# A change to a kernel

A Trainium2 kernel in raw Bass. Each change is traced through the code before it is run; then its result is given, and at the end why.

## The inputs

From the reference program:

~~~python
D_MODEL = 1024
BATCH = 1
SEQ = 256
DEPTH = 2
DEC_BATCH = 8
DEC_SEQ = 1
PAST_LEN = 2048
PAGE_SIZE = 128
A_HEADS = 6
A_NOPE = 64
A_ROPE = 32
A_VDIM = 64
Q_LORA = 256
KV_LORA = 128
ATTN_QBLOCK = 128
B_HEADS = 6
B_HDIM = 64
DIL_PATTERNS = ((128, 1), (512, 4), (2048, 16))
B_MAX_WINDOW = 2048
C_CH = 256
C_WIDTH = 31
A_WIDTH = A_HEADS * A_VDIM
B_WIDTH = B_HEADS * B_HDIM
MIX_WIDTH = A_WIDTH + B_WIDTH + C_CH
IN_COLS = Q_LORA + KV_LORA + A_ROPE + 3 * B_WIDTH + 2 * C_CH
PEER_HEADS = 8
N_KEYS = 128
N_EXPERTS = N_KEYS * N_KEYS
PEER_KDIM = 256
PEER_TOPK = 16
PEER_BLOCK = 128
ROPE_THETA = 10000.0
EPS = 1e-6
NEG_INF = -1e30
kernel_name = "hymba_mla_dilated_conformer_peer_step"
~~~

The reference program's inputs, by name, type and shape:

~~~text
x_prompt: float32 [1, 256, 1024]
x_sample: float32 [8, 1, 1024]
cache_kv_latent: float32 [2, 160, 128, 128]
cache_k_rope: float32 [2, 160, 128, 32]
state_win_k: float32 [2, 8, 2048, 6, 64]
state_win_v: float32 [2, 8, 2048, 6, 64]
state_conv: float32 [2, 8, 30, 256]
page_table: int32 [8, 16]
norm_mix: float32 [2, 1024]
w_in: float32 [2, 1024, 2080]
q_norm: float32 [2, 256]
w_uq: float32 [2, 256, 576]
kv_norm: float32 [2, 128]
w_ukv: float32 [2, 128, 768]
conv_w: float32 [2, 31, 256]
conv_b: float32 [2, 256]
conv_ln_g: float32 [2, 256]
conv_ln_b: float32 [2, 256]
w_out: float32 [2, 1024, 1024]
norm_ffn: float32 [2, 1024]
peer_wq: float32 [2, 1024, 2048]
peer_subkeys: float32 [2, 8, 2, 128, 128]
peer_u: float32 [2, 16384, 1024]
peer_v: float32 [2, 16384, 1024]
norm_final: float32 [1024]
~~~

## The kernel

This version passes the check below. Parts that the changes do not touch are left out, as marked.

~~~python
from contextlib import ExitStack
import numpy as np
import concourse.bass as bass
from concourse import mybir
F32 = mybir.dt.float32
F32R = mybir.dt.float32r
I32 = mybir.dt.int32
U32 = mybir.dt.uint32
ALU = mybir.AluOpType
ACT = mybir.ActivationFunctionType
AX = mybir.AxisListType.X
P = 128
D = 1024
KD = D // P
SEQ, NB = 256, 8
# ... lines 16 to 20 left out
NH = 6
HP = NH // 2
NOPE, ROPE, LAT = 64, 32, 128
HD = 64
# ... lines 25 to 29 left out
UQ = NH * (NOPE + ROPE)
SA, SB = float((NOPE + ROPE) ** -0.5), float(HD ** -0.5)
PH, NK, TOPK = 8, 128, 16
NSUB = 2 * PH
EPS = 1e-6
NEG = -1e30
DIL = (1, 4, 16)
UN = 4
JH = NK // 2
GG = 4
NGRP = SEQ // GG
# ... lines 41 to 47 stand in the diff
    jobs += [(("z", c, t), "A") for c in range(5) for t in range(3)]
    jobs += [(("cqT", 0), "A"), (("cqT", 1), "A"), (("ckvT",), "A"), (("krT",), "A"), (("ukT",), "A")]
    jobs += [(("q", t, n), "A") for t in range(3) for n in range(2)]
    jobs += [(("qbT", g), "V") for g in range(HP)] + [(("kbT", g), "V") for g in range(HP)]
    jobs += [(("qnT", g), "A") for g in range(HP)] + [(("qrT", g), "A") for g in range(2)] + [(("qrS",), "A")]
    jobs += [(("qlT", h), "V") for h in range(NH)]
    jobs += [(("va", t), "A") for t in range(2)]
    jobs += [(("cw",), "A"), (("sc", 0), "A"), (("sc", 1), "A"), (("gT", 0), "V"), (("gT", 1), "V")]
    jobs += [(("ext",), "V")]
# ... lines 57 to 78 stand in the diff
            jobs += [(("owT",), "V"), (("wT",), "V")]
        if s == WINDOW_STEP[2] + 3:
            jobs += [(("olT",), "V")]
    jobs += [(("mT", g), "A") for g in range(2 * HP)]
    jobs += [(("os",), "V")]
    jobs += [(("yt", t), "A") for t in range(3)]
    jobs += [(("ycT", c), "V") for c in range(2)]
    jobs += [(("xo", c, t), "VVA"[t]) for c in range(2) for t in range(3)]
    jobs += [(("fT", k), "VA"[k % 2]) for k in range(KD)]
    jobs += [(("skT", g), "A") for g in range(4)]
    for g in range(4):
        jobs += [(("pq", n), "A") for n in range(4 * g, 4 * g + 4)]
        if g:
            jobs += [(("s", t, g - 1), "A") for t in (2, 0, 1)]
    jobs += [(("s", t, 3), "A") for t in (2, 0, 1)]
    jobs += [(("slot", 0), "A"), (("pT",), "A"), (("pr",), "V"), (("slot", 1), "A")]
    jobs += [(("hB", 0), "A"), (("hB", 1), "A"), (("gy",), "A")]
    return jobs
JOBS = job_plan()
NUM = {name: n for n, (name, _) in enumerate(JOBS)}
# ... lines 99 to 101 left out
READ = {}
for _n, (_name, _who) in enumerate(JOBS):
    READ[_name] = (_who, sum(w == _who for _, w in JOBS[:_n + 1]))
def program(nc, A, C, outs):
    (y_p, y_s, lat_p, kr_p, wk_p, wv_p, cv_p, lat_s, kr_s, wk_s, wv_s, cv_s) = outs
    with ExitStack() as ctx:
# ... lines 108 to 110 left out
        def sem(name):
            s = ctx.enter_context(nc.semaphore(name))
            layer_sems.append(s)
            return s
        X = sb("X", [P, 3, D])
# ... lines 116 to 122 left out
        nmx = sb("nmx", [P, 2 * NH, 2])
# ... lines 124 to 140 left out
        big = sb("big", [P, BIG + TAIL])
        O_HT, O_HP, O_SLOT = 8192, 8192 + KD * T, 8192 + KD * T + 4096
        with nc.sbuf_tensor("region", [P, O_SLOT + 3 * T], F32) as region:
# ... lines 144 to 183 left out
        kvg = cut(LAT)
        past = cut(4 * NPG * LAT).rearrange("p (b g c) -> p b g c", b=4, g=NPG)
# ... lines 186 to 189 left out
        cbias = cut(384)
        mbias = cut(384)
        prob = slotT[:, :, :].rearrange("p s t -> p (s t)")[:, 0:768].rearrange("p (s c) -> p s c", s=2)
# ... lines 193 to 215 left out
        rT = cut(512).rearrange("p (g k) -> p g k", g=4)
        PPs = cut(2 * 512).rearrange("p (s c k) -> p s c k", s=2, c=4)
# ... lines 218 to 224 left out
        cT = region[:, O_HT:O_HT + 2048].rearrange("p (g k) -> p g k", g=4)
# ... lines 226 to 231 left out
        olr = dead[:, 0:NB * LAT].rearrange("p (b c) -> p b c", b=NB)
        owS = Pm[:, 0:384]
        owS2 = PPs.rearrange("p s c k -> p (s c k)")[:, 0:384]
# ... lines 235 to 281 left out
        product = sem("product")
        moved_v = sem("moved_by_vector")
        moved_a = sem("moved_by_scalar")
# ... lines 285 to 302 left out
        nmx_ready = sem("negmax_ready")
# ... lines 304 to 376 left out
        def wait_moved(eng, *name):
            who, n = READ[name]
            eng.wait_ge(moved[who], n)
        def bank(*name):
            return ps[:, BANK[NUM[name]]]
        def arrive(eng, *name):
            eng.wait_ge(product, NUM[name] + 1)
# ... lines 384 to 396 left out
        WCH = ([("w_in", c0, n) for c0, n in ZCH] + [("w_out", 512 * c, 512) for c in range(2)]
# ... lines 398 to 405 left out
        def _(sp):
# ... lines 407 to 411 left out
            with nc.allow_non_contiguous_dma(reason="page numbers to the partitions that load them, 4 KB once"):
                for g in range(P // 8):
                    sp.dma_start(pages[8 * g:8 * g + 8, :],
                                 A["page_table"].rearrange("b g -> g b")[g:g + 1, :].to_broadcast([8, NB])).then_inc(consts_ld, 16)
            for t, (t0, n) in enumerate(TOK[:2]):
                sp.dma_start(X[:, t, :], A["x_prompt"][0, t0:t0 + n, :]).then_inc(consts_ld, 16)
            sp.dma_start(X[0:NB, 2, :], A["x_sample"].rearrange("b s d -> (b s) d")).then_inc(consts_ld, 16)
            sp.wait_ge(consts_ld, 16 * 24)
            with sp.Fori(0, DEPTH) as l:
                def load_w(n):
                    if n in (5, 6):
                        sp.wait_ge(product, NUM["ol", 2 * n - 5] + 1)
                    elif n >= 2:
                        sp.wait_ge(product, W_LAST[n - 2])
                    name, c0, k = WCH[n]
# ... lines 427 to 440 left out
                sp.dma_start(kvg, A["kv_norm"][bass.ds(l, 1)].to_broadcast([P, LAT])).then_inc(small_ld, 16)
# ... lines 442 to 457 left out
                def load_vw(b):
                    if b >= 2:
                        sp.wait_ge(product, NUM["ol", (1152 * (b - 1) - 1) // 2048] + 1)
# ... lines 461 to 482 left out
                sp.wait_ge(product, W_LAST[6])
# ... lines 484 to 491 left out
                sp.wait_ge(product, W_LAST[9])
# ... lines 493 to 520 left out
            sp.dma_start(gfin, A["norm_final"].rearrange("(o d) -> o d", o=1).to_broadcast([P, D])).then_inc(f_gld, 16)
# ... lines 522 to 527 left out
        def _(pool):
            pool.memset(ones[:, :], 1.0)
            pool.memset(stat[:, :], 1.0).then_inc(ones_set, 1)
            with pool.Fori(0, DEPTH) as l:
# ... lines 532 to 537 left out
                def load_past(b, name, done):
                    row = bass.IndirectOffsetOnAxis(ap=pidx[:, b:b + 1].bitcast(U32), axis=0)
                    dst = past_of[b] if name == "cache_kv_latent" else pastr[:, b % 4]
                    pool.indirect_dma_start(dst.rearrange("p g c -> p (g c)"), None,
                                            A[name].rearrange("l n (s t) c -> (l n s) (t c)", s=8), row).then_inc(done, 16)
# ... lines 543 to 556 left out
                put(O(lat_s, l)[:, 0, :], z[0:NB, 2, CKV:CKV + LAT])
                put(O(kr_s, l)[:, 0, :], z[0:NB, 2, KR:KR + ROPE])
                pool.wait_ge(product, W_LAST[4])
# ... lines 560 to 575 left out
                wait_moved(pool, "rT", 3)
# ... lines 577 to 589 left out
                def gather(name, b, done):
                    row = bass.IndirectOffsetOnAxis(ap=eidx[:, b:b + 1].bitcast(U32), axis=0)
                    pool.indirect_dma_start(gath[b % 2], None, A[name].rearrange("l e d -> (l e) d"), row).then_inc(done, 16)
# ... lines 593 to 606 left out
        def _(pe):
            def begin(*name):
                n = NUM[name]
# ... lines 610 to 612 left out
            def turn(*name, parts):
                o = begin(*name)
                for src, rows, cols, c0 in parts:
                    mm = pe.transpose(o[0:cols, c0:c0 + rows], src, ident[0:rows, 0:rows])
                mm.then_inc(product, 1)
            def dense(name, parts, n_out, cols, conv=False):
# ... lines 619 to 623 left out
                mm.then_inc(product, 1)
            def dense_few(name, parts, n_out, cols):
# ... lines 626 to 631 left out
                mm.then_inc(product, 1)
            def tokens(src, c0, n=128):
                return [(src[0:m, t, c0:c0 + n], m, n, t0) for t, (t0, m) in enumerate(TOK)]
            pe.wait_ge(consts_ld, 16 * 24)
            pe.wait_ge(ones_set, 1)
            with pe.Fori(0, DEPTH) as l:
# ... lines 638 to 642 left out
                for c, (c0, n) in enumerate(ZCH):
# ... lines 644 to 685 left out
                def scores(u):
                    o = begin("S", u)
                    h = u % NH
                    for i, c0 in ((0, 0), (1, 128)):
                        K = 128 * (i + 1)
                        qs = slice(128 * i, 128 * i + 128)
                        if u < NH:
                            r0 = 32 * (h % 4)
                            pe.matmul(o[:, c0:c0 + K], qlT[:, h, qs], ckvT[:, 0:K], start=True, stop=False)
                            mm = pe.matmul(o[:, c0:c0 + K], qrT[r0:r0 + 32, h // 4, qs], krT[r0:r0 + 32, 0:K], start=False, stop=True)
                        else:
                            r0 = 64 * (h % 2)
                            mm = pe.matmul(o[:, c0:c0 + K], qbT[r0:r0 + 64, h // 2, qs], kbT[r0:r0 + 64, h // 2, 0:K], start=True, stop=True)
                    mm.then_inc(product, 1)
                def turn_probs(u):
# ... lines 701 to 704 left out
                    turn("PT", u, parts=[(prob[:, u % 2, 128 * i:128 * i + 128], 128, 128, 128 * i) for i in range(3)])
                def mix_values(u):
# ... lines 707 to 712 left out
                    pe.matmul(o[:, 64:128], pt[:, 256:384], v[1], start=False, stop=True).then_inc(product, 1)
                def turn_past(b):
                    if b == 0:
                        pe.wait_ge(past_ld, l * (16 * NB) + 16 * NB)
                    if b == 4:
                        pe.wait_ge(pastb_ld, l * (16 * 4) + 16 * 4)
                    for g in range(4):
                        turn("cT", b, g, parts=[(past_of[b][:, 4 * g + i, :], 128, 128, 128 * i) for i in range(4)])
                    if b == 4:
                        pe.wait_ge(pastr_ld, l * (16 * 4) + 16 * 4)
                    turn("rT", b, parts=[(pastr[:, b % 4, 4 * g:4 * g + 4, :].rearrange("p g c -> p (g c)"), 128, 128, 128 * g) for g in range(4)])
                def score_past(b):
                    wait_moved(pe, "rT", b)
                    o = begin("SC", b)
                    for g in range(4):
                        pe.matmul(o[32 * g:32 * g + 32, :], qlS[:, b, :], cT[:, g, :], start=True, stop=False, skip_group_check=True)
                    for i in range(4):
                        for g in range(4):
                            mm = pe.matmul(o[32 * g:32 * g + NH, 128 * i:128 * i + 128], qrB[:, b, i, :], rT[:, g, :],
                                           start=False, stop=True, skip_group_check=True)
                    mm.then_inc(product, 1)
                def turn_past_probs(b):
                    pe.wait_ge(lexp_ready, b + 1)
                    turn("PP", b, parts=[(Pm[:, 128 * i:128 * i + 128], 128, 128, 128 * i) for i in range(4)])
                def mix_past(b):
                    wait_moved(pe, "PP", b)
                    o = begin("ol", b)
                    for i in range(4):
                        for g in range(4):
                            mm = pe.matmul(o[32 * g:32 * g + 32, 0:LAT], PPs[:, b % 2, i, 32 * g:32 * g + 32], past_of[b][:, 4 * g + i, :],
                                           start=(i == 0), stop=(i == 3), skip_group_check=True)
                    mm.then_inc(product, 1)
                def mix_window(n):
# ... lines 746 to 752 left out
                                pe.wait_ge(vw_ld[b], 48)
                            val = z[0:NB, 2, VB:VB + 384] if d == 3 else vw_of[b][:, d, :]
                            pe.matmul(o[32 * g:32 * g + NH, 0:384], STw[0:rows, b, d, :], val, start=False, stop=False, skip_group_check=True)
                        for g in range(4):
                            mm = pe.matmul(o[32 * g:32 * g + NH, 384:386], STw[0:rows, 4 * n + g, d, :], ones[0:rows, 0:2],
                                           start=False, stop=(d == 3), skip_group_check=True)
                    mm.then_inc(product, 1)
                pe.wait_ge(spread_set, 1)
                o = begin("ext")
                pe.matmul(o[0:NB, 0:48], ckvT[:, SEQ:T], qlS[:, :, 0:NH], start=True, stop=False)
                pe.matmul(o[0:NB, 0:48], krT[0:32, SEQ:T], qrB[0:32, :, 0, :], start=False, stop=True).then_inc(product, 1)
# ... lines 764 to 790 stand in the diff
                        mix_window(0)
                        mix_window(1)
                    if s == WINDOW_STEP[2] + 2:
                        wait_moved(pe, "ow", 1)
                        o = begin("owT")
                        for h in range(NH):
                            r0 = 64 * (h % 2)
                            for n, src in enumerate((owS, owS2)):
                                c0 = NB * (h // 2) + 4 * n
                                mm = pe.matmul(o[r0:r0 + 64, c0:c0 + 4], src[:, 64 * h:64 * h + 64],
                                               ident.rearrange("p (g h) -> p h g", g=4)[:, h, :], start=True, stop=True, skip_group_check=True)
                        mm.then_inc(product, 1)
                        pe.wait_ge(wout_ready, 1)
# ... lines 804 to 809 stand in the diff
                            mm = pe.matmul(o[:, NH * b:NH * b + NH], olr[:, b, :], wsel[:, b, :], start=False, stop=True, skip_group_check=True)
                        mm.then_inc(product, 1)
                wait_moved(pe, "O", 2 * NH - 1)
                for g in range(2 * HP):
                    turn("mT", g, parts=[(oAB[:, t, 128 * g:128 * g + 128], 128, 128, 128 * t) for t in range(2)])
                wait_moved(pe, "olT")
                o = begin("os")
                for h in range(NH):
                    r0 = 64 * (h % 2)
                    mm = pe.matmul(o[r0:r0 + 64, NB * (h // 2):NB * (h // 2) + NB], wuv[:, HD * h:HD * h + HD], olT[:, :, h],
                                   start=True, stop=True, skip_group_check=True)
                mm.then_inc(product, 1)
# ... lines 822 to 845 left out
                for g in range(5):
# ... lines 847 to 851 left out
                    if g:
                        wait_moved(pe, "pq", 4 * g - 1)
                        for t in (2, 0, 1):
# ... lines 855 to 859 left out
                            mm.then_inc(product, 1)
# ... lines 861 to 926 left out
                for j in range(NK):
                    y_of(j)
                    if j == HB_TILE:
# ... lines 930 to 932 left out
                        for half in range(2):
# ... lines 934 to 937 left out
                            mm.then_inc(product, 1)
                    b = (j - GY_TILE) // STEP
                    if 0 <= b < NB and b % 2 and j == GY_TILE + STEP * b:
# ... lines 941 to 950 left out
                        mm.then_inc(product if b == NB - 1 else gy_used, 1)
                pe.wait_ge(product, len(JOBS))
                layer_end(pe, 0)
        @block.scalar
        def _(act):
            def read(*name):
                who, n = READ[name]
                seen[0] += 1
                assert who == "A" and n == seen[0], name
                return arrive(act, *name)
# ... lines 961 to 963 left out
            with act.Fori(0, DEPTH) as l:
# ... lines 965 to 970 left out
                for k in range(1, KD, 2):
                    o = read("hT", k)
                    act.activation(hT[:, k, :], o[:, 0:T], ACT.Copy, scale=g_mix[:, k:k + 1]).then_inc(moved_a, 1)
                act.wait_ge(small_ld, 16 * 9)
                act.wait_ge(pad_set, 2)
                for c, (c0, n) in enumerate(ZCH):
                    for t, (t0, m) in enumerate(TOK):
                        o = read("z", c, t)
                        if t == 2:
                            for g in range(4):
                                cols = slice(n // 4 * g, n // 4 * (g + 1))
                                dst = z[0:m, t, c0 + n // 4 * g:c0 + n // 4 * (g + 1)]
                                if c == 4 and g >= 2:
                                    e = act.activation(dst, o[32 * g:32 * g + m, cols], ACT.Sigmoid)
                                else:
                                    e = act.copy(dst, o[32 * g:32 * g + m, cols])
                            e.then_inc(moved_a, 1)
                        elif c < 4:
                            act.copy(z[0:m, t, c0:c0 + n], o[0:m, 0:n]).then_inc(moved_a, 1)
                        else:
                            act.copy(z[0:m, t, GA:GA + CC], o[0:m, 0:CC])
                            act.activation(z[0:m, t, GB:GB + CC], o[0:m, CC:2 * CC], ACT.Sigmoid).then_inc(moved_a, 1)
                    if c == 1:
                        roots((4,), slice(3, 9))
                for k in range(2):
                    o = read("cqT", k)
                    act.activation(cqT[:, k, :], o[:, 0:T], ACT.Copy, scale=g_q[:, k:k + 1]).then_inc(moved_a, 1)
                o = read("ckvT")
                act.copy(ckvT, o[:, 0:T]).then_inc(moved_a, 1)
                o = read("krT")
                act.copy(krT, o[:, 0:T]).then_inc(moved_a, 1)
                o = read("ukT")
                act.copy(ukT.rearrange("p g c -> p (g c)"), o[:, 0:384]).then_inc(moved_a, 1)
                for t, (t0, m) in enumerate(TOK):
                    for n in range(2):
# ... lines 1006 to 1009 left out
                        act.copy(qn, oh[:, :, 0:NOPE])
                        act.copy(qr, oh[:, :, NOPE:]).then_inc(moved_a, 1)
                for g in range(HP):
                    o = read("qnT", g)
                    act.copy(qnT[:, g, :], o[:, 0:T]).then_inc(moved_a, 1)
                o = read("qrT", 0)
                act.copy(qrT[:, 0, :], o[:, 0:T]).then_inc(moved_a, 1)
                o = read("qrT", 1)
                act.copy(qrT[0:64, 1, :], o[0:64, 0:T]).then_inc(moved_a, 1)
                o = read("qrS")
                for i in range(4):
                    e = act.copy(qrB[32 * i:32 * i + 32, :, i, :], o[32 * i:32 * i + 32, 0:48].rearrange("p (h b) -> p b h", h=NH))
                e.then_inc(moved_a, 1)
                for t in range(2):
                    o = read("va", t)
                    act.copy(va[:, t, :], o[:, 0:384]).then_inc(moved_a, 1)
                o = read("cw")
                act.copy(cwT.rearrange("p c j -> p (c j)"), o[:, 0:2 * CW]).then_inc(moved_a, 1)
                for c in range(2):
# ... lines 1029 to 1041 stand in the diff
                        for i, c0 in ((0, 0), (1, 128)):
                            pr_ = prob[:, s % 2, c0:c0 + 128 * (i + 1)]
                            e = act.activation(pr_, pr_, ACT.Exp, bias=nmx[:, s, i:i + 1], scale=SA if s < NH else SB,
                                               accum_out=den[:, s, i:i + 1] if s < NH else None)
                        e.then_inc(exp_ready, 1)
# ... lines 1047 to 1054 stand in the diff
                            act.wait_ge(product, NUM["PP", b - 1] + 1)
# ... lines 1056 to 1072 stand in the diff
                        for n, dst in enumerate((owS, owS2)):
                            o = read("ow", n)
                            act.wait_ge(wden_ready, n + 1)
                            act.activation(dst, o[:, 0:384], ACT.Copy, scale=rdw[:, n:n + 1]).then_inc(moved_a, 1)
                for g in range(2 * HP):
                    o = read("mT", g)
                    act.copy(mixT[:, g, 0:SEQ], o[:, 0:SEQ]).then_inc(moved_a, 1)
                for t, (t0, m) in enumerate(TOK):
                    o = read("yt", t)
                    act.copy(yt[0:m, t, :], o[0:m, 0:CC]).then_inc(moved_a, 1)
                roots((5,), slice(9, 12))
# ... lines 1084 to 1086 left out
                for c in range(2):
                    o = read("xo", c, 2)
                    for g in range(4):
                        e = act.copy(xoS[:, 512 * c + 128 * g:512 * c + 128 * g + 128], o[32 * g:32 * g + NB, 128 * g:128 * g + 128])
                    e.then_inc(moved_a, 1)
                roots((8,), slice(0, 3))
                for k in range(1, KD, 2):
                    o = read("fT", k)
                    act.activation(hT[:, k, :], o[:, 0:T], ACT.Copy, scale=g_ffn[:, k:k + 1]).then_inc(moved_a, 1)
                for g in range(4):
                    o = read("skT", g)
                    act.copy(skT[:, 4 * g:4 * g + 4, :].rearrange("p n c -> p (n c)"), o[:, 0:512]).then_inc(moved_a, 1)
                wait_moved(act, "fT", KD - 2)
                wait_moved(act, "fT", KD - 1)
                act.copy(hS, hT[:, :, SEQ:T])
                act.copy(hp[0], hT[:, :, 0:SEQ]).then_inc(h_high, 1)
                for g in range(5):
                    if g < 4:
                        for n in range(4 * g, 4 * g + 4):
                            o = read("pq", n)
                            act.copy(pqT[:, n, :], o[:, 0:T]).then_inc(moved_a, 1)
                    if g:
                        for t in (2, 0, 1):
                            t0, m = TOK[t]
                            o = read("s", t, g - 1)
                            act.copy(sc[0:m, t, 4 * g - 4:4 * g, :].rearrange("p n c -> p (n c)"), o[0:m, 0:512]).then_inc(moved_a, 1)
                def slots(t):
                    t0, m = TOK[t]
                    o = read("slot", t)
                    act.copy(slotT[:, :, t0:t0 + m], o[:, 0:384].rearrange("p (s c) -> p s c", s=3)[:, :, 0:m]).then_inc(moved_a, 1)
                def turned_high(j):
                    for half in range(2):
                        act.wait_ge(turned, 2 * j + half + 1)
                        act.copy(uT[j % 2][0][:, 512 * half:512 * half + 512], ps[:, 2 * (j % 2) + half, :]).then_inc(uT_high, 1)
# ... lines 1121 to 1132 left out
                for j in range(NK):
# ... lines 1134 to 1150 left out
                    if j == PT_TILE:
                        o = read("pT")
                        act.copy(pselT, o[0:TOPK, 0:3 * 64]).then_inc(moved_a, 1)
                    if j in SLOT_TILE.values():
# ... lines 1155 to 1157 left out
                        act.copy(slotT[:, :, t0:t0 + m], o[:, 0:384].rearrange("p (s c) -> p s c", s=3)[:, :, 0:m]).then_inc(moved_a, 1)
# ... lines 1159 to 1161 left out
                    if j >= JH:
                        g = j - JH
                        act.wait_ge(g_prod, g + 1)
                        if g < NGRP - 1:
                            act.copy(G[:, 1, GG * g:GG * g + GG, g + 1:JH],
# ... lines 1167 to 1169 left out
                def v_parts(j):
                    act.wait_ge(row_ld[j % UN], 16 * (NK // UN + j // UN + 1))
                    for half in range(2):
# ... lines 1173 to 1175 left out
                        act.copy(vp[j % 2][0][:, h], rows_t[j % UN][:, h]).then_inc(v_high, 1)
                def w_parts(j):
                    if j >= UN:
                        act.wait_ge(y_prod, 2 * (j - UN) + 2)
                    act.copy(wp[j % UN][0], G[:, j // JH, :, j % JH]).then_inc(w_high, 1)
# ... lines 1181 to 1186 left out
                for j in range(NK):
# ... lines 1188 to 1190 left out
                    if j == HB_TILE:
                        for half in range(2):
                            o = read("hB", half)
                            act.copy(hB[:, 512 * half:512 * half + 512], o[:, 0:512]).then_inc(moved_a, 1)
# ... lines 1195 to 1197 left out
                    if j == GY_TILE + STEP * NB:
                        o = read("gy")
                        for g in range(4):
                            e = act.copy(gyS[:, g, :], o[32 * g:32 * g + NB, 0:512])
                        e.then_inc(moved_a, 1)
# ... lines 1203 to 1208 left out
        def _(dve):
            steps, seen, last_tap = [0], [0], [0, 0]
            def step(ins):
                steps[0] += 1
                ins.then_inc(vstep, 1)
                return steps[0]
            def settle():
                dve.wait_ge(vstep, steps[0])
            def read(*name):
                who, n = READ[name]
                seen[0] += 1
                assert who == "V" and n == seen[0], name
                return arrive(dve, *name)
            def squares(dst, done):
                for t, (t0, m) in enumerate(TOK):
                    dve.tensor_tensor_reduce(dst[0:m, t, :], X[0:m, t, :], X[0:m, t, :], 1.0 / D, EPS, ALU.mult, ALU.add,
                                             stat[0:m, t:t + 1]).then_inc(done, 1)
            def rotate(x1, x2, cos, sin, ta, tb):
# ... lines 1227 to 1233 left out
                return dve.tensor_tensor(x2, x2, ta, ALU.add)
# ... lines 1235 to 1237 left out
            dve.tensor_reduce(hsel[:, 0:32], ident.rearrange("p (g h) -> p h g", g=4), AX, ALU.add).then_inc(hsel_set, 1)
            dve.wait_ge(hsel_set, 1)
            dve.tensor_reduce(hsel[:, 32:33], hsel[:, NH:32], AX, ALU.add)
            dve.tensor_scalar(pidx[:, :], pages[:, :], 8.0, sub[:, 0:1], ALU.mult, ALU.add).then_inc(rows_ready, 1)
            with dve.Fori(0, DEPTH) as l:
# ... lines 1243 to 1252 left out
                for k in range(0, KD, 2):
                    o = read("hT", k)
                    dve.tensor_scalar(hT[:, k, :], o[:, 0:T], g_mix[:, k:k + 1], None, ALU.mult).then_inc(moved_v, 1)
# ... lines 1256 to 1258 left out
                for i, (c0, n) in enumerate(((CQ, QL), (CKV, LAT))):
                    for t in range(3):
                        zz = z[:, t, c0:c0 + n]
                        step(dve.tensor_tensor_reduce(junk[:, 0:n], zz, zz, 1.0 / n, EPS, ALU.mult, ALU.add, stat[:, 3 + 3 * i + t:4 + 3 * i + t]))
# ... lines 1263 to 1267 left out
                cq, ckv = z[:, :, CQ:CQ + QL], z[:, :, CKV:CKV + LAT]
                dve.tensor_tensor(cq, cq, stat[:, 3:6].unsqueeze(2).to_broadcast([P, 3, QL]), ALU.mult).then_inc(lat_ready, 1)
                step(dve.tensor_tensor(ckv, ckv, stat[:, 6:9].unsqueeze(2).to_broadcast([P, 3, LAT]), ALU.mult))
                settle()
                step(dve.tensor_tensor(ckv, ckv, kvg.unsqueeze(1).to_broadcast([P, 3, LAT]), ALU.mult))
# ... lines 1273 to 1300 left out
                for g in range(HP):
                    o = read("qbT", g)
                    dve.tensor_copy(qbT[:, g, :], o[:, 0:T]).then_inc(moved_v, 1)
                for g in range(HP):
                    o = read("kbT", g)
                    dve.tensor_copy(kbT[:, g, :], o[:, 0:T]).then_inc(moved_v, 1)
                for h in range(NH):
                    o = read("qlT", h)
                    dve.tensor_copy(qlT[:, h, :], o[:, 0:T]).then_inc(moved_v, 1)
                settle()
                dve.wait_ge(moved_v, READ["qlT", NH - 1][1])
                dve.wait_ge(product, NUM["qrS",] + 1)
# ... lines 1313 to 1317 left out
                for c in range(2):
                    o = read("gT", c)
                    step(dve.tensor_copy(gT[:, c, CW - 1:CW - 1 + SEQ], o[:, 0:SEQ]))
                    dve.tensor_copy(gsT[:, c, :, CW - 1], o[:, SEQ:T]).then_inc(moved_v, 1)
# ... lines 1322 to 1324 left out
                def tap(n):
                    j, c = n // 2, n % 2
                    y, x, w = yT[:, c, 0:SEQ], gT[:, c, j:j + SEQ], cwT[:, c, j:j + 1]
                    if j == 0:
                        last_tap[c] = step(dve.tensor_scalar(y, x, w, g_cb[:, c:c + 1], ALU.mult, ALU.add))
                    else:
                        dve.wait_ge(vstep, last_tap[c])
                        last_tap[c] = step(dve.scalar_tensor_tensor(y, x, w, y, ALU.mult, ALU.add))
                def past_max(b):
                    o = arrive(dve, "SC", b)
                    step(dve.tensor_reduce(mxs[:, b:b + 1], o[:, 0:512], AX, ALU.max))
                    settle()
                    dve.tensor_scalar(nms[:, b:b + 1], mxs[:, b:b + 1], -SA, None, ALU.mult).then_inc(nms_ready, 1)
                def window_scores(b):
# ... lines 1339 to 1341 left out
                    dve.tensor_tensor(kpr2, kw[:, 2, :], o[:, 0:384], ALU.mult).then_inc(moved_v, 1)
                    settle()
                    step(dve.tensor_reduce(STw[:, b, 0:2, :], kprod.rearrange("p d (h c) -> p d h c", h=NH), AX, ALU.add))
                    wait_moved(dve, "qbc", b)
                    step(dve.tensor_reduce(STw[:, b, 2, :], kpr2.rearrange("p (h c) -> p h c", h=NH), AX, ALU.add))
                    settle()
                def window_new():
                    step(dve.tensor_tensor(kprod[0:NB, 0, :], z[0:NB, 2, QB:QB + 384], z[0:NB, 2, KB:KB + 384], ALU.mult))
                    settle()
                    step(dve.tensor_reduce(kprod[0:NB, 1, 0:NH], kprod[0:NB, 0, :].rearrange("p (h c) -> p h c", h=NH), AX, ALU.add))
                    step(dve.tensor_scalar(kpr2[0:NB, 0:NB], ident[0:NB, 0:NB], -1.0, -NEG, ALU.add, ALU.mult))
                    settle()
                    step(dve.tensor_tensor(STw[0:NB, :, 3, :], kprod[0:NB, 1, 0:NH].unsqueeze(1).to_broadcast([NB, NB, NH]),
                                           kpr2[0:NB, 0:NB].unsqueeze(2).to_broadcast([NB, NB, NH]), ALU.add))
                    settle()
                    dve.tensor_reduce(smx.rearrange("p (b h) -> p b h", b=NB), STw.rearrange("p b g h -> p b h g"), AX, ALU.max).then_inc(smx_ready, 1)
                def window_diag():
                    o = read("mx")
                    dve.tensor_reduce(smc[0:48, 0:1], o[0:48, 0:128], AX, ALU.max).then_inc(moved_v, 1)
                    wait_moved(dve, "mx")
                    dve.tensor_scalar(sdg[0:48, :], ident[0:48, 0:48], smc[0:48, 0:1], None, ALU.mult).then_inc(sdg_ready, 1)
                def window_less_max():
                    o = read("mb")
# ... lines 1365 to 1368 left out
                    e.then_inc(moved_v, 1)
# ... lines 1370 to 1373 left out
                def part_logits():
                    o = read("md")
                    dve.wait_ge(lexp_ready, NB)
                    step(dve.tensor_reduce(mall, o[0:NB, 0:128].rearrange("p (g h) -> p h g", g=4), AX, ALU.max))
# ... lines 1378 to 1386 left out
                    dve.tensor_tensor(pd, ein[:, 0:4, :], o[0:NB, 128:256].rearrange("p (g h) -> p g h", g=4), ALU.mult).then_inc(moved_v, 1)
                    wait_moved(dve, "md")
                    step(dve.tensor_reduce(rD, pd.rearrange("p g h -> p h g"), AX, ALU.add))
                    settle()
                    step(dve.tensor_tensor(rD, rD, ein[:, 4, :], ALU.add))
# ... lines 1392 to 1398 left out
                def window_sums(n):
                    o = arrive(dve, "ow", n)
                    step(dve.tensor_tensor(rdw[:, n:n + 1], o[:, 384:385], hsel[:, 32:33], ALU.add))
                    settle()
                    dve.reciprocal(rdw[:, n:n + 1], rdw[:, n:n + 1]).then_inc(wden_ready, 1)
                def window_out():
                    o = read("owT")
                    dve.tensor_copy(mixT[:, 3:6, SEQ:T], o[:, 0:24].rearrange("p (g b) -> p g b", g=3)).then_inc(moved_v, 1)
                def part_weights():
                    o = read("wT")
                    dve.tensor_tensor(wsel, hsel[:, 0:NH].unsqueeze(1).to_broadcast([P, NB, NH]),
                                      o[:, 0:NB].unsqueeze(2).to_broadcast([P, NB, NH]), ALU.mult).then_inc(moved_v, 1)
                    wait_moved(dve, "wT")
                    dve.nop().then_inc(wsel_ready, 1)
                o = read("ext")
                dve.tensor_tensor(extT, o[0:NB, 0:48].rearrange("p (b h) -> p b h", b=NB),
                                  ident[0:NB, 0:NB].unsqueeze(2).to_broadcast([NB, NB, NH]), ALU.mult).then_inc(moved_v, 1)
                wait_moved(dve, "ext")
# ... lines 1417 to 1430 stand in the diff
                        for i, c0 in ((0, 0), (1, 128)):
                            c1 = c0 + 128 * (i + 1)
                            e = dve.tensor_tensor_reduce(prob[:, u % 2, c0:c1], prob[:, u % 2, c0:c1], cnt[:, c0:c1], 1.0, 0.0,
                                                         ALU.mult, ALU.add, den[:, u, i:i + 1])
# ... lines 1435 to 1442 stand in the diff
                        window_new()
                    for n in range(5):
                        k = next(taps, None)
                        if k is not None:
                            tap(k)
                    u = s - 2
                    if u >= 0:
                        if u < NH:
                            dve.wait_ge(exp_ready, u + 1)
                        else:
                            dve.wait_ge(cnt_ready, u - NH + 1)
                        step(dve.reciprocal(rden[:, u, :], den[:, u, :]))
                        o = read("O", u)
                        settle()
                        dve.tensor_tensor(oAB[:, :, 64 * u:64 * u + 64], o[:, 0:128].rearrange("p (t c) -> p t c", t=2),
                                          rden[:, u, :].unsqueeze(2).to_broadcast([P, 2, 64]), ALU.mult).then_inc(moved_v, 1)
                    if s == WINDOW_STEP[0]:
                        window_diag()
                    if s == WINDOW_STEP[1]:
# ... lines 1462 to 1467 stand in the diff
                        window_sums(1)
                    if s == WINDOW_STEP[2] + 2:
                        window_out()
                        part_weights()
                    if s == WINDOW_STEP[2] + 3:
                        o = read("olT")
                        dve.tensor_copy(olT.rearrange("p b h -> p (b h)"), o[:, 0:48]).then_inc(moved_v, 1)
                for k in taps:
                    tap(k)
                o = read("os")
                dve.tensor_copy(mixT[:, 0:3, SEQ:T], o[:, 0:24].rearrange("p (g b) -> p g b", g=3)).then_inc(moved_v, 1)
                dve.wait_ge(product, NUM["mT", 2 * HP - 1] + 1)
                for c in range(2):
# ... lines 1481 to 1483 left out
                    step(dve.tensor_reduce(yT[:, c, SEQ:T], t1, AX, ALU.add))
                    settle()
                    step(dve.tensor_scalar(yT[:, c, SEQ:T], yT[:, c, SEQ:T], g_cb[:, c:c + 1], None, ALU.add))
                settle()
                dve.nop().then_inc(y_ready, 1)
                for t, (t0, m) in enumerate(TOK):
# ... lines 1490 to 1494 left out
                    step(dve.tensor_scalar(stat[0:m, 9 + t:10 + t], bnst[0:m, t, 7:8], EPS, None, ALU.add))
# ... lines 1496 to 1503 left out
                for c in range(2):
                    o = read("ycT", c)
                    dve.wait_ge(sig_ready, c + 1)
                    step(dve.tensor_scalar(ycs[:, 2, :], o[:, 0:T], g_lg[:, c:c + 1], g_lb[:, c:c + 1], ALU.mult, ALU.add))
                    settle()
                    dve.tensor_tensor(mixT[:, 6 + c, :], ycs[:, 2, :], ycs[:, c, :], ALU.mult).then_inc(moved_v, 1)
                    wait_moved(dve, "ycT", c)
                for c in range(2):
                    for t in range(2):
                        o = read("xo", c, t)
                        xs = X[:, t, 512 * c:512 * c + 512]
                        dve.tensor_tensor(xs, xs, o[:, 0:512], ALU.add).then_inc(moved_v, 1)
                wait_moved(dve, "xo", 1, 2)
                step(dve.tensor_tensor(X[0:NB, 2, :], X[0:NB, 2, :], xoS, ALU.add))
# ... lines 1518 to 1521 left out
                for k in range(0, KD, 2):
                    o = read("fT", k)
                    dve.tensor_scalar(hT[:, k, :], o[:, 0:T], g_ffn[:, k:k + 1], None, ALU.mult).then_inc(moved_v, 1)
# ... lines 1525 to 1540 left out
                def chosen(dst, ci_, ab, abf, hot_, tf, m, heads):
# ... lines 1542 to 1549 left out
                    for s in range(2):
                        for half in range(2):
# ... lines 1552 to 1562 left out
                            step(dve.tensor_reduce(dst(s)[:, n * half:n * half + n], flat, AX, ALU.add))
# ... lines 1564 to 1567 left out
                def sample_gates():
                    dve.wait_ge(tq_ready, 1)
                    dve.wait_ge(p1_ready, 1)
                    step(dve.tensor_tensor(pcand, tpk[0:64, 0, :].unsqueeze(2).to_broadcast([64, TOPK, TOPK]),
                                           tq[:, 0, :].unsqueeze(1).to_broadcast([64, TOPK, TOPK]), ALU.add))
# ... lines 1573 to 1580 left out
                    step(dve.tensor_reduce(psum2[:, 0:1], psel[:, 2, :], AX, ALU.add))
# ... lines 1582 to 1586 left out
                def second(t):
                    tv = top[:, t, :, :].rearrange("p (h s) k -> p h s k", s=2)
                    tf = topf[:, t, :, :].rearrange("p (h s) k -> p h s k", s=2)
                    for h in range(0, PH, 4):
                        step(dve.tensor_tensor(cand[:, h:h + 4].rearrange("p h (a b) -> p h a b", a=TOPK),
                                               tv[:, h:h + 4, 0, :].unsqueeze(3).to_broadcast([P, 4, TOPK, TOPK]),
                                               tv[:, h:h + 4, 1, :].unsqueeze(2).to_broadcast([P, 4, TOPK, TOPK]), ALU.add))
# ... lines 1594 to 1603 left out
                    step(dve.tensor_reduce(hsum[:, 0, :], gt, AX, ALU.add))
# ... lines 1605 to 1661 left out
                for j in range(NK):
# ... lines 1663 to 1677 left out
                    if j == PR_TILE:
                        o = read("pr")
                        dve.tensor_tensor(prm, o[:, 0:192].rearrange("p (n b) -> p n b", b=NB),
                                          bmask[:, :].unsqueeze(1).to_broadcast([P, 3 * PH, NB]), ALU.mult).then_inc(moved_v, 1)
# ... lines 1682 to 1686 left out
                        dve.tensor_scalar(eidx[:, :], efl[:, :], eoff[:, 0:1], None, ALU.add).then_inc(e_ready, 1)
# ... lines 1688 to 1706 left out
                for j in range(NK):
# ... lines 1708 to 1711 left out
                    if 0 <= r < NB and j == GZ_TILE + STEP * r:
                        wait_moved(dve, "hB", 1)
                        dve.wait_ge(erow_u_ld[r], l * 16 + 16)
                        dve.tensor_tensor_reduce(gath[r % 2], gath[r % 2], hB, 1.0, 0.0, ALU.mult, ALU.add, efl[:, r:r + 1]).then_inc(gz_ready, 1)
# ... lines 1716 to 1732 left out
                dve.tensor_scalar(pidx[:, :], pidx[:, :], float(n_rows), None, ALU.add).then_inc(rows_ready, 1)
# ... lines 1734 to 1770 left out
def kernel(**inputs):
# ... lines 1772 to 1774 left out
    arrays, A, C = {}, {}, {}
    for name, a in inputs.items():
        a = np.ascontiguousarray(a)
        arrays[f"in_{name}"] = a
        A[name] = nc.dram_tensor(f"in_{name}", a.shape, mybir.dt.from_np(a.dtype), kind="ExternalInput").ap()
    for name, a in constants().items():
        arrays[f"const_{name}"] = a
        C[name] = nc.dram_tensor(f"const_{name}", a.shape, F32, kind="ExternalInput").ap()
# ... lines 1783 to 1786 left out
~~~

## The check

Each version is built for the chip and then run in the instruction-level simulator with its race detector on. The run must end, and the outputs must be finite and agree with the reference within bounds. A version can fail by a data race, a semaphore race, a deadlock, NaN or inf, wrong values, a read of memory that it has not written, or a refusal by the build. The simulator fills memory that was never written with NaN and refuses most reads of bytes that still belong to an earlier tile. The race detector takes semaphore waits and drains, with what follows from them, as order. Queue order serves between TensorE's matmuls and transposes, except in the row-tile case below; on another engine it does not order a compute instruction's write after an earlier compute instruction's read, whatever the distance. It also counts as data races, when nothing orders them, two engines on one PSUM bank and 32-partition quadrant, reads included; two matmuls from different row tiles of one tiling mode into one bank and quadrant; and two Pool instructions in which different Q7 cores both read or both write the same 16 partitions, the cores being counted from each operand's start partition. A wait on an engine's compute instruction covers its earlier compute instructions. Most reads of SBUF or PSUM bytes last written under another tensor's name are refused, padding included.

## Change 1, to the kernel above

~~~diff
--- before.py
+++ after.py
@@ -41,7 +41,9 @@
 EXP_TILE = (21, 49, 31)
 SLOT_TILE = {0: 28, 1: 57}
 PT_TILE, PR_TILE = 39, 41
+PAST_STEP = (0, 1, 2, 3, 5, 6, 8, 9)
 WINDOW_STEP = (8, 9, 10)
+PART_STEP = 11
 HB_TILE, GZ_TILE, GY_TILE, STEP = 1, 6, 44, 4
 def job_plan():
     jobs = [(("hT", k), "VA"[k % 2]) for k in range(KD)]
@@ -57,22 +59,25 @@
     for s in range(2 * NH + 2):
         if s < 2 * NH:
             jobs.append((("S", s), "V"))
-        if s < NB:
-            jobs += [(("cT", s, g), "A") for g in range(4)] + [(("rT", s), "A")]
+        if s in PAST_STEP:
+            b = PAST_STEP.index(s)
+            jobs += [(("cT", b, g), "A") for g in range(4)] + [(("rT", b), "A")]
         if 1 <= s <= 2 * NH:
             jobs.append((("PT", s - 1), "A"))
-        if 1 <= s <= NB:
-            jobs.append((("SC", s - 1), "A"))
+        if s - 1 in PAST_STEP:
+            jobs.append((("SC", PAST_STEP.index(s - 1)), "A"))
         if s < NB:
             jobs.append((("qbc", s), "V"))
         if s >= 2:
             jobs.append((("O", s - 2), "V"))
-        if 2 <= s < NB + 2:
-            jobs.append((("PP", s - 2), "A"))
-        if 3 <= s < NB + 3:
-            jobs.append((("ol", s - 3), "A"))
-        if s in WINDOW_STEP:
-            jobs += [((("mx",), "V"), (("mb",), "V"), (("md",), "V"))[WINDOW_STEP.index(s)]]
+        if s - 2 in PAST_STEP:
+            jobs.append((("PP", PAST_STEP.index(s - 2)), "A"))
+        if s - 3 in PAST_STEP:
+            jobs.append((("ol", PAST_STEP.index(s - 3)), "A"))
+        if s in WINDOW_STEP[0:2]:
+            jobs += [((("mx",), "V"), (("mb",), "V"))[WINDOW_STEP.index(s)]]
+        if s == PART_STEP:
+            jobs += [(("md",), "V")]
         if s == WINDOW_STEP[2] + 1:
             jobs += [(("ow", 0), "A"), (("ow", 1), "A")]
         if s == WINDOW_STEP[2] + 2:
@@ -764,27 +769,27 @@
                 for s in range(2 * NH + 2):
                     if s < 2 * NH:
                         scores(s)
-                    if s < NB:
-                        turn_past(s)
+                    if s in PAST_STEP:
+                        turn_past(PAST_STEP.index(s))
                     if 1 <= s <= 2 * NH:
                         turn_probs(s - 1)
-                    if 1 <= s <= NB:
-                        score_past(s - 1)
+                    if s - 1 in PAST_STEP:
+                        score_past(PAST_STEP.index(s - 1))
                     if s < NB:
                         dense(("qbc", s), [(ident[0:NB, s:s + 1].to_broadcast([NB, P]), z[0:NB, 2, QB:QB + 384])], 128, 384)
                     if s >= 2:
                         mix_values(s - 2)
-                    if 2 <= s < NB + 2:
-                        turn_past_probs(s - 2)
-                    if 3 <= s < NB + 3:
-                        mix_past(s - 3)
+                    if s - 2 in PAST_STEP:
+                        turn_past_probs(PAST_STEP.index(s - 2))
+                    if s - 3 in PAST_STEP:
+                        mix_past(PAST_STEP.index(s - 3))
                     if s == WINDOW_STEP[0]:
                         pe.wait_ge(smx_ready, 1)
                         turn("mx", parts=[(smx, 128, 48, 0)])
                     if s == WINDOW_STEP[1]:
                         pe.wait_ge(sdg_ready, 1)
                         dense(("mb",), [(ones[0:48, :], sdg[0:48, :])], 128, 48)
-                    if s == WINDOW_STEP[2]:
+                    if s == PART_STEP:
                         turn("md", parts=[(mxs, 128, NB, 0), (dens, 128, NB, 128)])
                     if s == WINDOW_STEP[2] + 1:
                         pe.wait_ge(stw_ready, 1)
@@ -804,6 +809,7 @@
                         turn("wT", parts=[(ein[:, 0:4, :].rearrange("p g h -> p (g h)"), NB, 128, 0)])
                     if s == WINDOW_STEP[2] + 3:
                         pe.wait_ge(wsel_ready, 1)
+                        wait_moved(pe, "ol", NB - 1)
                         o = begin("olT")
                         pe.matmul(o[:, 0:48], z[0:NB, 2, CKV:CKV + LAT], wnew.rearrange("p b h -> p (b h)"), start=True, stop=False, skip_group_check=True)
                         for b in range(NB):
@@ -1029,13 +1035,14 @@
                     o = read("sc", c)
                     act.copy(gsT[:, c, :, 0:CW - 1], o[:, 0:240].rearrange("p (b j) -> p b j", b=NB)).then_inc(moved_a, 1)
                 for s in range(2 * NH + 2):
-                    if s < NB:
+                    if s in PAST_STEP:
+                        b = PAST_STEP.index(s)
                         for g in range(4):
-                            o = read("cT", s, g)
-                            if s >= 1 and g == 0:
-                                act.wait_ge(product, NUM["SC", s - 1] + 1)
+                            o = read("cT", b, g)
+                            if b >= 1 and g == 0:
+                                act.wait_ge(product, NUM["SC", b - 1] + 1)
                             act.copy(cT[:, g, :], o[:, 0:512]).then_inc(moved_a, 1)
-                        o = read("rT", s)
+                        o = read("rT", b)
                         act.copy(rT.rearrange("p g k -> p (g k)"), o[:, 0:512]).then_inc(moved_a, 1)
                     if s < 2 * NH:
                         act.wait_ge(nmx_ready, s + 1)
@@ -1047,8 +1054,8 @@
                     if 1 <= s <= 2 * NH:
                         o = read("PT", s - 1)
                         act.copy(probT[:, (s - 1) % 2, :], o[:, 0:384]).then_inc(moved_a, 1)
-                    if 1 <= s <= NB:
-                        b = s - 1
+                    if s - 1 in PAST_STEP:
+                        b = PAST_STEP.index(s - 1)
                         o = read("SC", b)
                         act.wait_ge(nms_ready, b + 1)
                         if b >= 1:
@@ -1056,17 +1063,19 @@
                         act.activation(Pm, o[:, 0:512], ACT.Exp, bias=nms[:, b:b + 1], scale=SA, accum_out=dens[:, b:b + 1]).then_inc(moved_a, 1)
                         act.wait_ge(moved_a, READ["SC", b][1])
                         act.nop().then_inc(lexp_ready, 1)
-                    if 2 <= s < NB + 2:
-                        o = read("PP", s - 2)
-                        act.copy(PPs[:, s % 2, :, :].rearrange("p c k -> p (c k)"), o[:, 0:512]).then_inc(moved_a, 1)
-                    if 3 <= s < NB + 3:
-                        o = read("ol", s - 3)
-                        act.copy(olr[:, s - 3, :], o[:, 0:LAT]).then_inc(moved_a, 1)
+                    if s - 2 in PAST_STEP:
+                        b = PAST_STEP.index(s - 2)
+                        o = read("PP", b)
+                        act.copy(PPs[:, b % 2, :, :].rearrange("p c k -> p (c k)"), o[:, 0:512]).then_inc(moved_a, 1)
+                    if s - 3 in PAST_STEP:
+                        b = PAST_STEP.index(s - 3)
+                        o = read("ol", b)
+                        act.copy(olr[:, b, :], o[:, 0:LAT]).then_inc(moved_a, 1)
                     if s == WINDOW_STEP[1]:
                         wait_moved(act, "mb")
                         flat = STw.rearrange("p b g h -> p (b g h)")
                         act.activation(flat, flat, ACT.Exp, scale=SB).then_inc(sexp_ready, 1)
-                    if s == WINDOW_STEP[2]:
+                    if s == PART_STEP:
                         act.wait_ge(ein_ready, 1)
                         act.activation(ein, ein, ACT.Exp, scale=SA).then_inc(eexp_ready, 1)
                     if s == WINDOW_STEP[2] + 1:
@@ -1417,14 +1426,6 @@
                 step(dve.tensor_reduce(snew, extT.rearrange("p b h -> p h b"), AX, ALU.add))
                 taps = iter(range(2 * CW))
                 for s in range(2 * NH + 2):
-                    if s < 2 * NH:
-                        o = read("S", s)
-                        dve.tensor_tensor(prob[:, s % 2, :], o[:, 0:384], mbias if s < NH else cbias, ALU.add).then_inc(moved_v, 1)
-                        wait_moved(dve, "S", s)
-                        for i, c0 in ((0, 0), (1, 128)):
-                            step(dve.tensor_reduce(nmx[:, s, i:i + 1], prob[:, s % 2, c0:c0 + 128 * (i + 1)], AX, ALU.max))
-                        settle()
-                        dve.tensor_scalar(nmx[:, s, :], nmx[:, s, :], -SA if s < NH else -SB, None, ALU.mult).then_inc(nmx_ready, 1)
                     u = s - 1
                     if NH <= u < 2 * NH:
                         dve.wait_ge(exp_ready, u + 1)
@@ -1435,8 +1436,16 @@
                             if i == 0:
                                 step(e)
                         e.then_inc(cnt_ready, 1)
-                    if 1 <= s <= NB:
-                        past_max(s - 1)
+                    if s < 2 * NH:
+                        o = read("S", s)
+                        dve.tensor_tensor(prob[:, s % 2, :], o[:, 0:384], mbias if s < NH else cbias, ALU.add).then_inc(moved_v, 1)
+                        wait_moved(dve, "S", s)
+                        for i, c0 in ((0, 0), (1, 128)):
+                            step(dve.tensor_reduce(nmx[:, s, i:i + 1], prob[:, s % 2, c0:c0 + 128 * (i + 1)], AX, ALU.max))
+                        settle()
+                        dve.tensor_scalar(nmx[:, s, :], nmx[:, s, :], -SA if s < NH else -SB, None, ALU.mult).then_inc(nmx_ready, 1)
+                    if s - 1 in PAST_STEP:
+                        past_max(PAST_STEP.index(s - 1))
                     if s < NB:
                         window_scores(s)
                     if s == NB - 1:
@@ -1462,6 +1471,7 @@
                         window_less_max()
                     if s == WINDOW_STEP[2]:
                         window_probs()
+                    if s == PART_STEP:
                         part_logits()
                     if s == WINDOW_STEP[2] + 1:
                         window_sums(0)
~~~

### Trace

1. Hunks in order.
 - Constants: `PAST_STEP = (0, 1, 2, 3, 5, 6, 8, 9)` and `PART_STEP = 11` are added.
 - `job_plan`: cT/rT, SC, PP and ol move to steps PAST_STEP[b] + 0, 1, 2 and 3; md moves from step 10 to 11. `NUM`, `READ`, banks and product counts shift.
 - PE: the same moves for `turn_past`, `score_past`, `turn_past_probs`, `mix_past` and md.
 - PE: `wait_moved(pe, "ol", NB - 1)` is added before olT.
 - Scalar: cT/rT copies, `Pm`/`dens`, `PPs[:, b % 2]`, `olr[:, b]` and the exponential of `ein` move.
 - Vector: the count block (`prob[:, u % 2]`, `den`, `cnt_ready`) goes before the S block; `past_max` follows PAST_STEP; `part_logits` moves to step 11.

2. Do plan and engines list jobs in one order?
 - Step 0: S0, cT0 x4, rT0, qbc0.
 - Step 5: S5, cT and rT of b=4, PT4, qbc5, O3, PP3, ol2. SC is absent since 4 is not in PAST_STEP.
 - Step 9: S9, cT and rT of b=7, PT8, SC6, O7, ol5, mb.
 - Step 11: S11, PT10, O9, PP7, ol6, md, ow0, ow1.
 - Step 12: PT11, O10, ol7, owT, wT. Step 13: O11, olT.
 - PE issues exactly these. Scalar reads cT, rT, PT, SC, PP, ol, then ow. Vector reads S, qbc, O, then mx/mb/md, owT/wT, olT. So `assert who == "A" and n == seen[0]` holds, and likewise for "V".

3. Is `cT` or `rT` overwritten early? Both are single. The copy for b waits `product, NUM["SC", b - 1] + 1`; `rT` follows on the same engine after that wait. At step 5, SC3 was issued at step 4. PE reads them after `wait_moved(pe, "rT", b)`, which covers the earlier cT copies. Closed.

4. Can that wait deadlock? At step 3 scalar holds cT(3,0) until SC2. PE must issue cT x4, rT3 and PT2 before SC2. From S3, SC2 is the eighth job, so with eight rotating banks it needs only the last job of step 2. Its earlier needs are exp(2) and rT2, both scalar step 2. `begin` and `BANK` are left out; from the plan, distances do not grow, since steps with gaps have fewer jobs.

5. `Pm`: the exponential for b waits product PP b-1.
 - For b=7 at step 10, PP6 is also step 10: 8+2. PE issues SC7, then O8, then PP6 after lexp_ready 7, which scalar gave at step 9. Scalar then proceeds.
 - For b=4 at step 6, PP3 was step 5. Closed.

6. `PPs[:, b % 2]`: the old index `s % 2` equalled b%2 while s=b+2; the new code uses b in writer and reader.
 - PP7 writes half 1 at step 11; ol5 read that half at step 9 and scalar arrived on ol5 there.
 - Generally PAST_STEP[b]+2 is at least PAST_STEP[b-2]+4, later than ol(b-2). Closed.

7. `owS = Pm[:, 0:384]` and `owS2 = PPs...[:, 0:384]` alias buffers now used later. Does ow at step 11 destroy live data?
 - `Pm` was last read by PP7 on PE at step 11; scalar's `read("PP", 7)` precedes the ow write.
 - `PPs` has 4*128 = 512 columns per half, so owS2 lies wholly in half 0. Its last reader is ol6, and scalar reads ol6 at step 11 before ow.
 - ol7 at step 12 still reads half 1, columns 512 to 1023, which owS2 does not touch. Closed by 384 < 512.

8. `olr`: olT reads all eight parts. Formerly ow moved after ol7, so the ow wait implied it. Now ol7 is copied at step 12 after ow1. The added `wait_moved(pe, "ol", NB - 1)` supplies the order. Scalar reaches ol7 after PT11, which needs only cnt(11), produced by vector at step 12. No cycle.

9. md: it transposes `mxs` and `dens`. On PE, `turn_past_probs(7)` at step 11 waits `lexp_ready, 8` first. That follows scalar's b=7 exponential, which itself waited `nms_ready, 8`. Both tiles are complete. The last SC is step 10, so md could not have stayed at step 10 without that wait; moving it to 11 is consistent.

10. The step 11 chain. Scalar does exp(11), PT10, PP7, ol6, then `ein_ready`, then ow with `wden_ready`. Vector does cnt(10), S11, O9, `part_logits`, `window_sums(0)`, `window_sums(1)`. PE's ow needs `stw_ready`, linked to `window_probs`, which vector still calls at step 10. `part_logits` needs md and the `ein` exponential; neither needs vector work after `part_logits`. wT at step 12 waits `wout_ready`. No cycle in the printed lines.

11. Vector reorder: does cnt(s-1) before S(s) block? cnt waits `exp_ready, s`, given by scalar step s-1, which needs nmx_ready s from vector step s-1. Scalar's preceding cT copies need SC of PE step s-1 at most. PE's PT(s-2) there needs cnt(s-2), now at the start of vector step s-1. Every arrow points backwards.

12. Does S(s) write `prob[:, s % 2]` while old data is read? Its arrival on S(s) implies PE finished PT(s-2), which is earlier in PE order; the Trainium skill says matmuls complete in program order. PT(s-2) waited cnt or exp. So the vector in-place access of s-2 is also ordered, through `cnt_ready`. cnt(s-1) touches the other half. For i=0 `step(e)` counts; i=1 raises `cnt_ready`. `rden` later waits `cnt_ready, u - NH + 1`. Closed.

13. PSUM: SC is read by vector, then by scalar after `nms_ready`; ow is read by vector, then scalar after `wden_ready`. The skill makes simultaneous reads of one bank and quadrant collide; both pairs remain waited.

14. Loads. pastr for b=4..7 waits rT 3 and PE waits `pastr_ld` at b=4, now step 5. `load_vw(7)` waits ol (1152*6-1)//2048 = 3, at step 6, before ow at 11. `load_w(6)` waits ol7, now at step 12, after ow. If SP issued it before a vw load, `mix_window` would starve. The call order is in left-out lines; the printed waits only show that the vw loads need earlier ol counts.

15. Weighing. No printed access loses its order and no printed wait cycle appears. The riskiest access is olT reading `olr[:, 7]`, closed by the new wait on ol; next is owS2 over `PPs`, closed by the half sizes and scalar's read of ol6. The residual risk is a hang from the unprinted SP order. The forecast is a pass.

Verdict before the run: it passes the check (chance of passing: 80 in 100).

### Result

The version passed the check. It also gave the right result on a Trainium2 chip.

## Why change 1 passed

A near version failed with a data race:

~~~text
RaceCondition: Single-core race (core 0)
READ(big) without proper synchronization with prior op WRITE(big) which is Activation instruction #173, but this READ is only synchronized with Activation instructions through #172.
Prior Instruction I-10697 : ACT TensorCopy wait:S[product]>=172 out=[dt.float32@big_set+7904:[[33872, 128], [1, 128]]] in=[dt.float32@ps_set+1536:[[4096, 128], [1, 128]]]  update:S[moved_by_scalar]++1
[cut]
~~~

From that version to this one:

~~~diff
--- before.py
+++ after.py
@@ -810,4 +810,5 @@
                     if s == WINDOW_STEP[2] + 3:
                         pe.wait_ge(wsel_ready, 1)
+                        wait_moved(pe, "ol", NB - 1)
                         o = begin("olT")
                         pe.matmul(o[:, 0:48], z[0:NB, 2, CKV:CKV + LAT], wnew.rearrange("p b h -> p (b h)"), start=True, stop=False, skip_group_check=True)
~~~

The weakest place is the last part of the past attention. In the kernel before the change, `ol` 7 was copied at step 10, ahead of the `ow` copies of step 11, so PE's `wait_moved(pe, "ow", 1)` also covered it. With `PAST_STEP` ending in 9, the copy `act.copy(olr[:, b, :], o[:, 0:LAT])` for b = 7 falls at step 12, after both `ow` copies. At step 13, olT reads `olr[:, b, :]` for all eight b. Neither the `ow` wait nor `wsel_ready`, which comes from Vector, covers that copy; `wait_moved(pe, "ol", NB - 1)` does.

The near version lacks only that line. Its prior instruction is a 128-by-128 scalar copy that waits for `product` to reach 172. Counting the plan gives `NUM["ol", 7]` = 171, so 172 is its arrival value, and 171 mod 8 is bank 3, matching `ps_set+1536`. The write is therefore the copy of `ol` 7. The message does not name the reader; it is likely olT's matmul on `olr[:, 7, :]`. PE had seen Scalar only through #172, one instruction short.

The deciding rule comes from the message, and the Trainium skill's overview agrees: engines run in parallel and only semaphores order them.

The trace in hindsight. The forecast was right. Step 8 decided it: it placed the `ol` 7 copy at step 12 after the `ow` copies and closed the read with the added wait, which is exactly what the near version lacks. Recounted: 1152*6 - 1 = 6911, and 6911 // 2048 = 3; PP6 falls at step 10, ol5 at step 9, and SC2 is the eighth job from S3. Steps 4 and 14 rested on left-out lines, the bank rotation and SP's load order; the pass settles that neither hangs. The message's bank for `ol` 7 agrees with rotation over eight banks.

To carry over. When a copy is moved later in a software pipeline, check each reader that was ordered by a wait on a later copy of the same engine: once the moved copy falls behind that one, the reader needs something else that covers the moved copy, for example a wait on it or on a later compute instruction of that engine.
